# A change to a kernel

A Trainium2 kernel in Tile. Each change is traced through the code before it is run; then its result is given, and at the end why.

## The inputs

From the reference program:

~~~python
D_MODEL = 1024
BATCH = 1
SEQ = 256
DEPTH = 1
N_MIXERS = 2
D_RNN = 1280
LRU_BLOCKS = 16
LRU_BLOCK_W = D_RNN // LRU_BLOCKS
CONV_W = 4
LRU_C = 8.0
N_HEADS = 16
N_KV_HEADS = 4
HEAD_DIM = 64
GROUP = N_HEADS // N_KV_HEADS
WINDOW = 128
ATT_BLOCK = WINDOW
Q_DIM = N_HEADS * HEAD_DIM
KV_DIM = N_KV_HEADS * HEAD_DIM
QKV_DIM = Q_DIM + 2 * KV_DIM
N_GROUPS = 4
EXPERTS_PER_GROUP = 8
N_EXPERTS = N_GROUPS * EXPERTS_PER_GROUP
TOP_K = 2
D_EXPERT = 512
MOE_BLOCK = 128
ALPHA = (2 * DEPTH) ** 0.25
BETA = (8 * DEPTH) ** -0.25
LN_EPS = 1e-5
N_REC_LAYERS = (DEPTH + N_MIXERS - 1) // N_MIXERS
N_ATT_LAYERS = DEPTH // N_MIXERS
DEPTH_2 = 2
ALPHA_2 = (2 * DEPTH_2) ** 0.25
BETA_2 = (8 * DEPTH_2) ** -0.25
N_A = (DEPTH_2 + 1) // 2
N_B = DEPTH_2 // 2
D_FF = 2816
ML_HEADS = 4
ML_DQK = D_MODEL // (2 * ML_HEADS)
ML_DV = D_MODEL // ML_HEADS
ML_QK = ML_HEADS * ML_DQK
ML_PROJ = 2 * ML_QK + 2 * D_MODEL + 4 * ML_HEADS
CHUNK = 64
N_Q_HEADS = D_MODEL // HEAD_DIM
BLOCK = 128
def setup_inputs(seed=0):
    out = dict(first_inputs(seed))
    for name, value in second_inputs(seed + 1).items():
        if name != "x":
            out[name + "_2"] = value
    return out
def setup_inputs(seed=0):
    import zlib
    import numpy as np
    out = dict(_drawn_inputs(seed))
    spreads = {}
    factors = {'rec_conv_b': 2.821,
     'rec_b_r': 34.006,
     'rec_b_i': 26.102,
     'moe_b_group': 4.853,
     'moe_b_expert': 4.93,
     'ml_norm_g_2': 26.488,
     'at_sink_2': 31.648}
    for name, (base, spread) in spreads.items():
        noise = np.random.default_rng([zlib.crc32(name.encode()), seed]).standard_normal(out[name].shape)
        drawn = base * np.exp(spread * noise) if base else spread * noise
        out[name] = __import__('jax').numpy.asarray(drawn.astype(out[name].dtype))
    for name, factor in factors.items():
        out[name] = (out[name] * factor).astype(out[name].dtype)
    return out
~~~

## The kernel

This version passes the check below. Parts that the changes do not touch are left out, as marked.

~~~python
import math
from contextlib import ExitStack
import numpy as np
import concourse.bass as bass
import concourse.tile as tile
from concourse import mybir
F32 = mybir.dt.float32
F16 = mybir.dt.float16
I32 = mybir.dt.int32
AF = mybir.ActivationFunctionType
OP = mybir.AluOpType
AX = mybir.AxisListType.X
P = 128
S = 256
D = 1024
KD = D // P
NT = S // P
D_RNN = 1280
CT = D_RNN // P
BW = 80
N_EXP = 32
CAP = 32
D_EXP = 512
D_FF = 2816
NF = D_FF // P
H = 4
DV = 256
NQ = 16
HD = 64
EPS = 1e-5
ALPHA1 = 2.0 ** 0.25
ALPHA2 = 4.0 ** 0.25
WIN = 128
BIG = 1e30
SW = 256.0
SX = 16.0
SH = 4.0
SY = 4.0
CE = 2048
RAW = 2
GATE_PAIRS = [[kt for kt in range(CT)
# ... lines 42 to 44 left out
N_PAIRS = sum(len(x) for x in GATE_PAIRS)
GATE_M_PER_CHUNK = 5
GATE_COLS = max(sum(len(x) for x in GATE_PAIRS[m:m + GATE_M_PER_CHUNK])
                for m in range(0, CT, GATE_M_PER_CHUNK)) * P
class Stream:
# ... lines 50 to 52 left out
        self.live = {"s": [], "h": []}
# ... lines 54 to 62 left out
    def add(self, ap, cols, kind, pool="s"):
        self.chunks.append((ap, cols, kind, pool))
        return len(self.chunks) - 1
    def _slot(self, pool, c, dtype):
        live = self.live[pool]
        while live and live[0][1]:
            live.pop(0)
        if len(live) >= self.cap[pool]:
            return None
        live.append([c, False])
        if pool == "s":
            return self.spool.tile([P, CE], F32, tag="w", name=f"ws{c}")
        if dtype == F32:
            return self.hpool.tile([P, CE], F32, tag="wp", name=f"wm{c}")
        return self.hpool.tile([P, 2, CE], F16, tag="wp", name=f"wp{c}")
    def _free(self, pool, c):
        for e in self.live[pool]:
            if e[0] == c:
                e[1] = True
    def loads(self):
        while self.dma_at < len(self.chunks):
            c = self.dma_at
            ap, cols, kind, pool = self.chunks[c]
            if pool == "h" and any(x[2] != "raw" for x in self.chunks[self.prep_at:c]):
                return
            t = self.given.get(pool) if pool not in self.cap else self._slot(pool, c, F32)
            if t is None:
                return
            self.stage[c] = t
            if c == self.halves:
                self.nc.sync.dma_start(t[:, :cols // 2], ap[:, :cols // 2])
                self.nc.sync.dma_start(t[:, cols // 2:cols], ap[:, cols // 2:])
            else:
                self.nc.sync.dma_start(t[:, :cols], ap)
            self.dma_at += 1
    def give(self, name, ap):
        self.given[name] = ap
        self.loads()
# ... lines 101 to 126 left out
    def pump(self, n=1):
        self.loads()
        if not self.hold:
            for _ in range(n):
                if self.prep_at >= self.limit or not self.prep_one():
                    break
        self.loads()
    def get(self, c):
        while self.prep_at <= c:
            if not self.prep_one():
                raise RuntimeError(f"chunk {c} cannot be had")
        self.loads()
        if self.chunks[c][2] == "raw":
            return self.stage[c]
        return self.pair[c]
    def done(self, c):
        if self.chunks[c][2] == "raw":
            self.stage.pop(c, None)
            if self.chunks[c][3] in self.cap:
                self._free(self.chunks[c][3], c)
        else:
            self.pair.pop(c, None)
            self._free("h", c)
class Build:
    def __init__(self, tc, ins, out, ns=7, nh=7, stages=None):
        self.tc, self.nc, self.i, self.out = tc, tc.nc, ins, out
        self.ns, self.nh = ns, nh
        self.stages = stages
    def mm3(self, ps, w, x, first, last, swap=False):
        mm = self.nc.tensor.matmul
        wh, wl = w
        xh, xl = x
        a = ((wh, xh), (wl, xh), (wh, xl))
        for n, (l, r) in enumerate(a):
            mm(ps, l, r, start=first and n == 0, stop=last and n == 2)
    def run(self):
        with ExitStack() as ctx:
            tc, nc = self.tc, self.nc
            ctx.enter_context(tc.manual_schedule())
            self.cp = ctx.enter_context(tc.tile_pool(name="cp", bufs=1))
            self.act = ctx.enter_context(tc.tile_pool(name="act", bufs=1))
            sp = ctx.enter_context(tc.tile_pool(name="sp", bufs=self.ns))
            hp = ctx.enter_context(tc.tile_pool(name="hp", bufs=self.nh))
            self.pj = ctx.enter_context(tc.tile_pool(name="pj", bufs=4, space=bass.MemoryType.PSUM))
            self.po = ctx.enter_context(tc.tile_pool(name="po", bufs=1, space=bass.MemoryType.PSUM))
# ... lines 172 to 175 left out
    def bank(self, name):
        return self.pj.tile([P, 512], F32, tag="pj", name=name)
    def plan(self):
        st, i = self.st, self.i
        self.c = {}
        def seq(key, ap, kind):
            self.c[key] = [st.add(ap[n], ap.shape[-1], kind) for n in range(ap.shape[0])]
# ... lines 183 to 192 left out
        for q in range(N_EXP // 4):
            for m, h in (("w1", 0), ("w3", 0), ("w1", 1), ("w3", 1), ("w2", 0), ("w2", 1)):
                for e in range(4):
                    self.c["moe"][q, m, h, e] = st.add(i["moe_" + m][4 * q + e, h], CE, "raw",
                                                             first[n] if n < len(first) else
                                                             cyc[(n - len(first)) % len(cyc)])
                    n += 1
        st.halves = self.c["moe"][N_EXP // 4 - 1, "w2", 1, 3]
        self.moe_first, self.moe_last = self.c["moe"][0, "w1", 0, 0], len(st.chunks) - 1
        for f in range(4):
            if f == 0:
                self.c["ffn_in", f] = [st.add(i["ffn_in"][f][j], CE, "raw" if j < RAW else SW) for j in range(NF)]
            else:
                seq(("ffn_in", f), i["ffn_in"][f], SW)
            seq(("ffn_out", f), i["ffn_out"][f], SW)
# ... lines 208 to 213 left out
                seq("at_qkv", i["at_qkv"], SW)
                seq("at_out", i["at_out"], SW)
    def const_tile(self, shape, dtype, name):
        return self.cp.tile(shape, dtype, name=name)
    def consts(self):
        nc, i = self.nc, self.i
        self.st.loads()
        jp = self.const_tile([P, P], I32, "jp")
        nc.gpsimd.iota(jp, pattern=[[1, P]], base=0, channel_multiplier=-1)
        self.ident = self.const_tile([P, P], F32, "ident")
        nc.vector.tensor_scalar(self.ident, jp, 0.0, None, op0=OP.is_equal)
        self.jp = jp
        self.rp = self.const_tile([P, 9, CT], F32, "rp")
        nc.scalar.dma_start(self.rp, i["rec_par"])
        self.lnc = self.const_tile([P, 2, 8, KD], F32, "lnc")
        nc.scalar.dma_start(self.lnc, i["ln_col"])
        self.lns = self.const_tile([P, 2, 8, KD], F32, "lns")
        nc.vector.tensor_scalar(self.lns, self.lnc, SX, None, op0=OP.mult)
        self.mhalf = self.const_tile([P, 1], F32, "mhalf")
        nc.gpsimd.memset(self.mhalf, -0.5)
        self.gb = self.const_tile([64, 2], F32, "gb")
        nc.scalar.dma_start(self.gb, i["ml_gb"])
        self.sk = self.const_tile([P, NQ // 2, 4], F32, "sk")
        self.xa = self.act.tile([P, NT, D], F32, name="xa")
        nc.scalar.dma_start(self.xa, i["x_tok"])
        self.xhl = self.act.tile([P, CE], F32, name="xhl")
        xhl = self.xhl.bitcast(F16).rearrange("p (a k s) -> p a k s", a=2, k=KD)
        self.xh, self.xl = xhl[:, 0], xhl[:, 1]
        self.rr = self.act.tile([P, NT, D], F32, name="rr")
    def ln_rows(self, n):
        t = self.act.tile([P, 2, D], F32, tag="lnr", name=f"lnr{n}")
        self.nc.gpsimd.dma_start(t, self.i["ln_row"][n:n + 1].to_broadcast([P, 2, D]))
        self.lnr = t
    def rstd(self, out, var, eps):
        nc = self.nc
        nc.gpsimd.tensor_scalar_add(out, var, eps)
        nc.gpsimd.tensor_tensor(out, out, self.mhalf.to_broadcast(list(out.shape)), op=OP.pow)
    def ln_a(self, n, tt, src, rc):
        nc = self.nc
        r = self.rr[:, tt]
        mv = self.ln_stats(n, tt, r, [
            lambda h=h: nc.vector.scalar_tensor_tensor(r[:, h * 512:(h + 1) * 512], self.xa[:, tt, h * 512:(h + 1) * 512],
                                                       rc, src[h], op0=OP.mult, op1=OP.add) for h in range(2)])
        return r, mv
    def ln_stats(self, n, tt, r, make):
        nc = self.nc
        stt = self.act.tile([P, 2, 6], F32, tag="bst", bufs=2, name=f"bst{n}_{tt}")
        mv = self.act.tile([P, 3], F32, tag="mv", bufs=2, name=f"mv{n}_{tt}")
        for m in make:
            m()
        for h in range(2):
            nc.vector.bn_stats(stt[:, h], r[:, h * 512:(h + 1) * 512])
        nc.vector.bn_aggr(mv[:, 0:2], stt)
        return mv
    def ln_z(self, z, r, mv, eps):
        self.rstd(mv[:, 2:3], mv[:, 1:2], eps)
        for h in range(2):
            s = slice(h * 512, (h + 1) * 512)
            self.nc.vector.tensor_scalar(z[:, s], r[:, s], mv[:, 0:1], mv[:, 2:3], op0=OP.subtract, op1=OP.mult)
        return z
    def ln_t(self, n, tt, z, split=True, defer=False):
        nc = self.nc
        tab = self.lns if split else self.lnc
        xs = self.act.tile([P, KD, P], F32, tag="xs", bufs=2, name=f"xs{n}_{tt}")
        t0 = tt * P
        ps = [self.po.tile([P, 512], F32, tag=f"po{tt}{h}", name=f"lt{n}_{tt}{h}") for h in range(2)]
        def high(h):
            ks = slice(4 * h, 4 * h + 4)
            nc.scalar.activation(self.xh[:, ks, t0:t0 + P], xs[:, ks, :], AF.Copy)
        for h in range(2):
            for k in range(4):
                kk = 4 * h + k
                nc.tensor.transpose(ps[h][:, k * P:(k + 1) * P], z[:, kk * P:(kk + 1) * P], self.ident)
        for h in range(2):
            for k in range(4):
                kk = 4 * h + k
                src, g, b = ps[h][:, k * P:(k + 1) * P], tab[:, 0, n, kk:kk + 1], tab[:, 1, n, kk:kk + 1]
                if k == 3:
                    nc.scalar.activation(xs[:, kk, :], src, AF.Identity, scale=g, bias=b)
                else:
                    nc.vector.tensor_scalar(xs[:, kk, :], src, g, b, op0=OP.mult, op1=OP.add)
            if split and not defer:
                high(h)
        def lows():
            for h in range(2):
                ks = slice(4 * h, 4 * h + 4)
                nc.vector.tensor_tensor(self.xl[:, ks, t0:t0 + P], xs[:, ks, :], self.xh[:, ks, t0:t0 + P],
                                        op=OP.subtract)
        def both():
            high(0)
            high(1)
            lows()
        if defer:
            return xs, both
        if split:
            lows()
        return xs
    def ln_x(self, tt, z):
        nc = self.nc
        nc.gpsimd.tensor_tensor(self.xa[:, tt], z, self.lnr[:, 0], op=OP.mult)
        nc.gpsimd.tensor_tensor(self.xa[:, tt], self.xa[:, tt], self.lnr[:, 1], op=OP.add)
    def ln_final(self, tt, r, mv, eps):
        nc = self.nc
        self.rstd(mv[:, 2:3], mv[:, 1:2], eps)
        sl = [slice(h * 512, h * 512 + 512) for h in range(2)]
        for s in sl:
            nc.vector.scalar_tensor_tensor(r[:, s], r[:, s], mv[:, 0:1], self.lnr[:, 0, s], op0=OP.subtract, op1=OP.mult)
        for n, s in enumerate(sl):
            nc.vector.scalar_tensor_tensor(r[:, s], r[:, s], mv[:, 2:3], self.lnr[:, 1, s], op0=OP.mult, op1=OP.add)
            (nc.sync, nc.scalar)[n].dma_start(self.out[tt * P:(tt + 1) * P, s], r[:, s])
    def x3(self, k, ts=slice(0, S)):
        return self.xh[:, k, ts], self.xl[:, k, ts]
    def wpair(self, t, a, b):
        return t[:, 0, a:b], t[:, 1, a:b]
    def out_proj(self, n, key, yh, yl, nk, scale, alpha, fill, split=True, final=False, order=None, hooks={}):
        nc, st = self.nc, self.st
        ids = self.c[key]
        lead = min(6, nk - 1)
        po = [[self.po.tile([P, 512], F32, tag=f"po{t}{h}", name=f"po{n}_{t}{h}") for h in range(2)] for t in range(2)]
        used = {}
        def step(t, k):
            c = ids[k // 2]
            w = st.get(c)
            o = (k % 2) * D
            for h in range(2):
                self.mm3(po[t][h], (yh[:, k, t * P:(t + 1) * P], yl[:, k, t * P:(t + 1) * P]),
                         self.wpair(w, o + h * 512, o + h * 512 + 512), k == 0, k == nk - 1)
            used[c] = used.get(c, 0) + 1
            if used[c] == 4:
                st.done(c)
            if t == 0 or used[c] == 4:
                st.pump(2)
        rc, eps = alpha * scale, EPS * scale * scale
        if order is None:
            order = [(0, k) for k in range(lead)]
            for k in range(lead, nk):
                order += [(0, k), (1, k - lead)]
        for m, (t, k) in enumerate(order):
            if m in hooks:
                hooks[m]()
            if m == len(order) - 4:
                st.hold = True
            step(t, k)
        rest = [k for k in range(nk) if (1, k) not in order]
        r0, mv0 = self.ln_a(n, 0, po[0], rc)
        if final:
            self.ln_final(0, r0, mv0, eps)
            for k in rest:
                step(1, k)
            r1, mv1 = self.ln_a(n, 1, po[1], rc)
            self.ln_final(1, r1, mv1, eps)
            return
        z0 = self.ln_z(r0, r0, mv0, eps)
        for k in rest[:-2]:
            step(1, k)
        xs0 = self.ln_t(n, 0, z0, split)
        self.ln_x(0, z0)
        step(1, nk - 2)
        step(1, nk - 1)
        r1, mv1 = self.ln_a(n, 1, po[1], rc)
        z1 = self.ln_z(r1, r1, mv1, eps)
        fill(0, 0, xs0)
        st.hold = False
        st.pump(1)
        xs1 = self.ln_t(n, 1, z1, split)
        self.ln_x(1, z1)
        fill(0, 1, xs0)
        fill(1, 0, xs1)
        fill(1, 1, xs1)
    def rglru(self):
        nc, st, i = self.nc, self.st, self.i
        with ExitStack() as ctx:
            wk = ctx.enter_context(self.tc.tile_pool(name="rg", bufs=2))
            xc = wk.tile([P, CT, S], F32, bufs=1, name="xc")
            aa = wk.tile([P, CT, S], F32, bufs=1, name="aa")
            vv = wk.tile([P, CT, S], F32, bufs=1, name="vv")
            mm_ = wk.tile([P, CT, S], F32, bufs=1, name="mm_")
            self.ln_rows(0)
            self.router_consts()
            cw, cb, br, bi, lam = 0, 4, 5, 6, 7
            xw = st.get(self.c["x"][0]).rearrange("p (k s) -> p k s", k=KD)
            for h in range(2):
# ... lines 396 to 401 left out
            def proj(key, m, pump=True):
                c = self.c[key][m // 2]
                w = st.get(c)
                p = self.bank(f"pr{key}{m}")
                for k in range(KD):
                    a = ((m % 2) * KD + k) * P
                    self.mm3(p[:, :S], self.wpair(w, a, a + P), xp(k), k == 0, k == KD - 1)
                if m % 2:
                    st.done(c)
                    if pump:
                        st.pump(2)
                return p
            st.get(self.c["rec_in_r"][0])
            rp = self.rp
            g = wk.tile([P, 6, CT], F32, bufs=1, name="rgp")
# ... lines 417 to 424 left out
            xrp = [wk.tile([P, S + 4], F32, bufs=1, name=f"xrp{n}") for n in range(3)]
# ... lines 426 to 429 left out
            def gate(m):
                c = self.c["gates"][m // GATE_M_PER_CHUNK]
                w = st.get(c)
                n0 = sum(len(GATE_PAIRS[q]) for q in range(m - m % GATE_M_PER_CHUNK, m))
                p = self.bank(f"pg{m}")
                for gi in range(2):
                    cc = self.c["gates"][gi * 2 + m // GATE_M_PER_CHUNK]
# ... lines 437 to 444 left out
                tr = wk.tile([P, S], F32, name=f"tr{m}", tag="tr")
                ti = wk.tile([P, S], F32, name=f"ti{m}", tag="ti")
# ... lines 447 to 454 left out
            def conv(m, p):
                t = xrp[m % 3]
                nc.scalar.activation(t[:, 3:3 + S], p[:, :S], AF.Copy, scale=inv)
                x = xc[:, m]
                nc.vector.tensor_scalar(x, t[:, 0:S], rp[:, cw, m:m + 1], rp[:, cb, m:m + 1], op0=OP.mult, op1=OP.add)
                for k in range(1, 4):
                    nc.vector.scalar_tensor_tensor(x, t[:, k:k + S], rp[:, cw + k, m:m + 1], x, op0=OP.mult, op1=OP.add)
# ... lines 462 to 472 left out
            def gelu(m):
                gl[m] = wk.tile([P, S], F32, name=f"gl{m}", tag="tr")
                nc.scalar.activation(gl[m], ps.pop(m)[:, :S], AF.Gelu_apprx_tanh, scale=inv)
            yb = {}
            def mix(m):
                nc.vector.tensor_tensor(vv[:, m], vv[:, m], mm_[:, m], op=OP.mult)
                nc.vector.tensor_tensor_scan(vv[:, m], aa[:, m], vv[:, m], 0.0, op0=OP.mult, op1=OP.add)
                yb[m] = wk.tile([P, S], F32, name=f"yy{m}", tag="ti")
                nc.vector.scalar_tensor_tensor(yb[m], vv[:, m], 0.5 * SY, gl[m], op0=OP.mult, op1=OP.mult)
                nc.scalar.activation(yh[:, m], yb[m], AF.Copy)
            def low(m):
                nc.vector.tensor_tensor(yl[:, m], yb[m], yh[:, m], op=OP.subtract)
# ... lines 485 to 497 left out
            low(CT - 1)
            self.logits = self.bank("logits")
            self.xs = {}
            def fill(tt, part, xs):
                self.xs[tt] = xs
                if part == 1:
                    return
                for k in range(KD):
                    nc.tensor.matmul(self.logits[:, tt * 36:tt * 36 + 36], xs[:, k], self.wr[:, k], start=k == 0,
                                     stop=k == KD - 1)
            self.wr = self.act.tile([P, KD, 36], F32, name="wr")
            nc.scalar.dma_start(self.wr, i["moe_r"])
            self.out_proj(0, "rec_out", yh, yl, CT, SY * SW, ALPHA1, fill, split=False)
    def softplus(self, pool, z, shape, name):
        nc = self.nc
        t = [pool.tile(shape, F32, bufs=1, name=f"{name}{n}") for n in range(4)]
        self.log1pexp(t, z)
        nc.vector.scalar_tensor_tensor(t[3], z, 0.0, t[2], op0=OP.max, op1=OP.add)
        return t[3]
    def log1pexp(self, t, z):
        nc = self.nc
        V = nc.vector
# ... lines 520 to 529 left out
    def router_consts(self):
        nc = self.nc
        V = nc.vector
        T = lambda shape, name: self.cp.tile(shape, F32, name=name)
# ... lines 534 to 547 left out
    def router(self, wk):
        nc = self.nc
        T = lambda shape, name: wk.tile(shape, F32, bufs=1, name=name)
        V = nc.vector
        jf, jm, ones = self.jf, self.jm, self.ones
        L = T([P, NT, 36], "L")
        V.tensor_tensor(L, self.logits[:, :72].rearrange("p (t n) -> p t n", t=NT),
                        self.rb[:, None, :].to_broadcast([P, NT, 36]), op=OP.add)
        G = L[:, :, 0:4]
        def first_max(x, n, o, name):
            m, f, c = T([P, NT, 1], name + "m"), T([P, NT, 1], name + "f"), T([P, NT, n], name + "c")
            V.tensor_reduce(m, x, axis=AX, op=OP.max)
            for t in range(NT):
                V.scalar_tensor_tensor(c[:, t], x[:, t], m[:, t], jm[:, 0:n], op0=OP.is_equal, op1=OP.mult)
            V.tensor_reduce(f, c, axis=AX, op=OP.min)
            for t in range(NT):
                V.tensor_scalar(o[:, t], jm[:, 0:n], f[:, t], None, op0=OP.is_equal)
            return m
        go = T([P, NT, 4], "go")
        gm = first_max(G, 4, go, "g")
        M = T([P, 3, NT, 32], "M")
        X = T([P, NT, 32], "X")
# ... lines 570 to 576 left out
        V.tensor_tensor(M[:, 2], M[:, 0], M[:, 1], op=OP.add)
        p = self.bank("rank")
        nc.tensor.matmul(p[:, 0:32], self.tri, M[:, 2, 0], start=True, stop=True)
        nc.tensor.matmul(p[:, 32:64], ones, M[:, 2, 0], start=True, stop=False)
# ... lines 581 to 587 left out
        R = p[:, 0:64].rearrange("p (t e) -> p t e", t=NT)
# ... lines 589 to 593 left out
        slot = T([P, NT, 2], "slot")
# ... lines 595 to 599 left out
        def gates():
            gg = T([P, NT, 1], "gg")
            V.tensor_reduce(gg, ge, axis=AX, op=OP.add)
            V.reciprocal(gg, gg)
            V.tensor_scalar(gt[:, :, 0:1], gt[:, :, 1:2], 1.0, None, op0=OP.add)
            V.reciprocal(gt[:, :, 0:1], gt[:, :, 0:1])
            V.tensor_tensor(gt[:, :, 0:1], gt[:, :, 0:1], gg, op=OP.mult)
            V.tensor_tensor(gt[:, :, 1:2], gt[:, :, 1:2], gt[:, :, 0:1], op=OP.mult)
        def spill():
# ... lines 609 to 615 left out
            V.tensor_tensor(gov, gov, gov2, op=OP.add)
            pf = self.bank("flag")
            nc.tensor.matmul(pf[:, 0:1], ones, cnt, start=True, stop=True)
            flag = wk.tile([P, 1], I32, bufs=1, name="flag")
# ... lines 620 to 622 left out
    def moe(self, fill):
        nc, st, i = self.nc, self.st, self.i
        V = nc.vector
        with ExitStack() as ctx:
            wk = ctx.enter_context(self.tc.tile_pool(name="mo", bufs=2))
            flat = lambda t: t.rearrange("p a b -> p (a b)")
            acc = wk.tile([P, NT, D], F32, bufs=1, name="acc")
            yb = wk.tile([P, 2, D], F32, bufs=1, name="yb")
            hx = wk.tile([P, 4, D_EXP], F32, bufs=1, name="hx")
            slot, gt, gates, spill = self.router(wk)
            lnr = self.act.tile([P, 2, D], F32, tag="lnr", name="lnrw")
            for n, t in (("hx", flat(hx)), ("acc", flat(acc)), ("xhl", self.xhl), ("y", flat(yb)), ("r", flat(self.rr)),
                         ("lnr", flat(lnr))):
                st.give(n, t)
            nq = N_EXP // 4
            jq = self.jq
            sq = wk.tile([P, nq, NT, 2], F32, bufs=1, name="sq")
            for q in range(nq):
                V.tensor_scalar(sq[:, q], slot, float(-P * q), None, op0=OP.add)
            nc.scalar.dma_start(self.sk, i["at_sink"].to_broadcast([P, NQ // 2, 4]))
            def select(q):
                oh = wk.tile([P, NT, P], F32, name=f"oh{q}", tag="oh")
                og = wk.tile([P, NT, P], F32, name=f"og{q}", tag="og")
                t2 = wk.tile([P, NT, P], F32, name=f"ot{q}", tag="ot")
                for t in range(NT):
                    V.tensor_scalar(og[:, t], jq, sq[:, q, t, 0:1], None, op0=OP.is_equal)
                    V.tensor_scalar(t2[:, t], jq, sq[:, q, t, 1:2], None, op0=OP.is_equal)
                V.tensor_tensor(oh, og, t2, op=OP.add)
                xg = wk.tile([P, KD, P], F32, name=f"xg{q}", tag="xg")
                for h in range(2):
                    p = self.bank(f"xg{q}_{h}")
                    for k in range(4):
                        kk = 4 * h + k
                        for t in range(NT):
                            nc.tensor.matmul(p[:, k * P:(k + 1) * P], self.xa[:, t, kk * P:(kk + 1) * P], oh[:, t],
                                             start=t == 0, stop=t == NT - 1)
                    V.tensor_copy(xg[:, 4 * h:4 * h + 4], p.rearrange("p (k s) -> p k s", k=4))
                if q == 0:
                    gates()
                for t in range(NT):
                    V.tensor_scalar(og[:, t], og[:, t], gt[:, t, 0:1], None, op0=OP.mult)
                    V.scalar_tensor_tensor(og[:, t], t2[:, t], gt[:, t, 1:2], og[:, t], op0=OP.mult, op1=OP.add)
                p = self.bank(f"st{q}")
                for t in range(NT):
                    nc.tensor.transpose(p[:, t * P:(t + 1) * P], og[:, t], self.ident)
                sT = wk.tile([P, S], F32, name=f"sT{q}", tag="sT")
                nc.scalar.activation(sT, p[:, :S], AF.Copy)
                return xg, sT
            def quad_in(q, xg):
                hp = {}
                for m in ("w1", "w3"):
                    hp[m] = self.bank(f"h{m}{q}")
                for h in range(2):
                    for m in ("w1", "w3"):
                        ws = [st.get(self.c["moe"][q, m, h, e]) for e in range(4)]
                        for k in range(4):
                            for e in range(4):
                                r = slice(e * CAP, (e + 1) * CAP)
                                nc.tensor.matmul(hp[m][r, :], xg[:, 4 * h + k, r], ws[e][:, k * 512:(k + 1) * 512],
                                                 start=h == 0 and k == 0, stop=h == 1 and k == 3)
                        for e in range(4):
                            st.done(self.c["moe"][q, m, h, e])
                        st.loads()
                hd = hx[:, q % 2]
                nc.scalar.activation(hd, hp["w1"], AF.Silu)
                V.tensor_tensor(hd, hd, hp["w3"], op=OP.mult)
                return hd
            def quad_t(q, hd):
                p = self.bank(f"ht{q}")
                for k in range(4):
                    nc.tensor.transpose(p[:, k * P:(k + 1) * P], hd[:, k * P:(k + 1) * P], self.ident)
                hT = hx[:, 2 + q % 2].rearrange("p (k s) -> p k s", k=4)
                nc.scalar.activation(hT, p.rearrange("p (k s) -> p k s", k=4), AF.Copy)
                return hT
            def quad_out(q, hT, sT):
                yp = [self.po.tile([P, 512], F32, tag=f"po0{n}", name=f"yp{q}_{n}") for n in range(2)]
                for h in range(2):
                    ws = [st.get(self.c["moe"][q, "w2", h, e]) for e in range(4)]
                    if q == nq - 1 and h == 1:
                        steps = [[(e, k) for e in (0, 1)] for k in (0, 1)] + [[(2, 0)], [(2, 1), (3, 0)], [(3, 1)]]
                    else:
                        steps = [[(e, k) for e in range(4)] for k in range(2)]
                    for step in steps:
                        for n in range(2):
                            for e, k in step:
                                r = slice(e * CAP, (e + 1) * CAP)
                                nc.tensor.matmul(yp[n][r, :], hT[:, 2 * h + k, r],
                                                 ws[e][:, k * D + n * 512:k * D + n * 512 + 512],
                                                 start=h == 0 and k == 0, stop=h == 1 and k == 1)
                    for e in range(4):
                        st.done(self.c["moe"][q, "w2", h, e])
                    st.loads()
                y = yb[:, q % 2]
                for n in range(2):
                    nc.scalar.activation(y[:, n * 512:(n + 1) * 512], yp[n], AF.Copy)
                return y
            def combine_mm(q, y, sT, t, n):
                last = q == nq - 1
                c = self.po.tile([P, 512], F32, tag=f"po{1 - t if last else 1}{n}", name=f"cb{q}_{t}{n}")
                nc.tensor.matmul(c, sT[:, t * P:(t + 1) * P], y[:, n * 512:(n + 1) * 512], start=True, stop=True)
                return c
            def combine_add(c, t, n):
                s = slice(n * 512, (n + 1) * 512)
                V.tensor_tensor(acc[:, t, s], acc[:, t, s], c, op=OP.add)
            def combine(q, y, sT):
                for t in range(NT):
                    for n in range(2):
                        combine_add(combine_mm(q, y, sT, t, n), t, n)
            nxt = select(0)
            prev = None
            for q in range(nq):
                xg, sT = nxt
                hd = quad_in(q, xg)
                if q + 1 < nq:
                    nxt = select(q + 1)
                if prev:
                    combine(*prev)
                hT = quad_t(q, hd)
                if q == nq - 1:
                    st.limit = len(st.chunks)
                prev = (q, quad_out(q, hT, sT), sT)
                if q == 0:
                    V.tensor_scalar(acc, self.xa, ALPHA1, None, op0=OP.mult)
                    gov, flag = spill()
                    self.overflow(wk, acc, hx, yb, gov, flag)
                if q == 3:
                    self.ln_rows(1)
            st.hold = True
            c = {(t, n): combine_mm(*prev, t, n) for t in range(NT) for n in range(2)}
            stt = wk.tile([P, NT, 2, 6], F32, bufs=1, name="mst")
            mv = wk.tile([P, NT, 3], F32, bufs=1, name="mmv")
            def stat(t, n):
                combine_add(c[t, n], t, n)
                V.bn_stats(stt[:, t, n], acc[:, t, n * 512:(n + 1) * 512])
            def agg(t):
                V.bn_aggr(mv[:, t, 0:2], stt[:, t])
                self.rstd(mv[:, t, 2:3], mv[:, t, 1:2], EPS)
            def norm(t):
                for n in range(2):
                    s = slice(n * 512, (n + 1) * 512)
                    V.tensor_scalar(self.rr[:, t, s], acc[:, t, s], mv[:, t, 0:1], mv[:, t, 2:3], op0=OP.subtract,
                                    op1=OP.mult)
            stat(0, 0)
            stat(0, 1)
            agg(0)
            stat(1, 0)
            norm(0)
            stat(1, 1)
            agg(1)
            xs0, split0 = self.ln_t(1, 0, self.rr[:, 0], defer=True)
            norm(1)
            for part in range(RAW):
                fill(0, part, xs0)
            xs1, split1 = self.ln_t(1, 1, self.rr[:, 1], defer=True)
            for t in range(NT):
                self.ln_x(t, self.rr[:, t])
            split0()
            split1()
            for part in range(RAW):
                fill(1, part, xs1)
            st.hold = False
            st.pump(2)
    def overflow(self, wk, acc, hx, yb, gov, flag):
        nc, i = self.nc, self.i
        V = nc.vector
        n = nc.values_load(flag[0:1, 0:1], min_val=0, max_val=2 * S)
        with self.tc.If(n > 0):
            hT = yb[:, 1].rearrange("p (k s) -> p k s", k=4)
            sg = hx[:, 0, 0:S]
            g2 = wk.tile([P, NT, N_EXP], F32, bufs=1, name="ovg")
            wb = [hx[:, 1], hx[:, 3]]
            with self.tc.For_i(0, N_EXP, 1) as e:
                flat = {m: i["moe_" + m][bass.ds(e, 1)].rearrange("a h p c -> p (a h) c") for m in ("w1", "w3", "w2")}
                for f in range(4):
                    ps = self.bank(f"ovp{f}")
                    for n_, m in enumerate(("w1", "w3")):
                        for h in range(2):
                            src = flat[m][:, h, :].rearrange("p (k c) -> p k c", k=4)[:, :, f * P:(f + 1) * P]
                            nc.sync.dma_start(wb[h].rearrange("p (k c) -> p k c", k=4), src)
                        for t in range(NT):
                            for k in range(KD):
                                nc.tensor.matmul(ps[:, n_ * S + t * P:n_ * S + (t + 1) * P],
                                                 wb[k // 4][:, (k % 4) * P:(k % 4 + 1) * P], self.xs[t][:, k],
                                                 start=k == 0, stop=k == KD - 1)
                    nc.scalar.activation(sg, ps[:, :S], AF.Silu)
                    V.tensor_tensor(hT[:, f], sg, ps[:, S:], op=OP.mult)
                for nn in range(2):
                    ps = [self.bank(f"ovo{nn}{t}") for t in range(NT)]
                    for f in range(4):
                        nc.sync.dma_start(wb[f % 2], flat["w2"][:, f // 2, (f % 2) * D + nn * 512:(f % 2) * D + nn * 512 + 512])
                        for t in range(NT):
                            nc.tensor.matmul(ps[t], hT[:, f, t * P:(t + 1) * P], wb[f % 2], start=f == 0, stop=f == 3)
                    for t in range(NT):
                        s = slice(nn * 512, nn * 512 + 512)
                        V.scalar_tensor_tensor(acc[:, t, s], ps[t], gov[:, t, 0:1], acc[:, t, s], op0=OP.mult, op1=OP.add)
                V.tensor_copy(g2[:, :, 0:N_EXP - 1], gov[:, :, 1:N_EXP])
                V.tensor_copy(gov[:, :, 0:N_EXP - 1], g2[:, :, 0:N_EXP - 1])
    def ffn_fill(self, f):
        st = self.st
        self.__dict__.setdefault("jb", {})
        def fill(tt, part, xs):
            for j in range(2 * part, 2 * part + 2):
                w = st.get(self.c["ffn_in", f][j])
                if tt == 0:
                    self.jb[f, j] = self.bank(f"j{f}_{j}")
                for a in range(2):
                    self.ffn_mm(self.jb[f, j], w, a, slice(tt * P, (tt + 1) * P))
                if tt == 1:
                    st.done(self.c["ffn_in", f][j])
                    if j < 3:
                        st.pump(1)
        return fill
    def raw_fill(self, f):
        st = self.st
        self.__dict__.setdefault("jb", {})
        def fill(tt, j, xs):
            c = self.c["ffn_in", f][j]
            w = st.get(c)
            if tt == 0:
                self.jb[f, j] = self.bank(f"j{f}_{j}")
            for a in range(2):
                o = a * S + tt * P
                for k in range(KD):
                    b = (k * 2 + a) * P
                    self.nc.tensor.matmul(self.jb[f, j][:, o:o + P], w[:, b:b + P], xs[:, k], start=k == 0,
                                          stop=k == KD - 1)
            if tt == 1:
                st.done(c)
        return fill
    def ffn_mm(self, p, w, a, ts):
        for k in range(KD):
            o = (k * 2 + a) * P
            self.mm3(p[:, a * S + ts.start:a * S + ts.stop], self.wpair(w, o, o + P), self.x3(k, ts), k == 0,
                     k == KD - 1)
    def ffn(self, f, n, nfill, final=False):
        nc, st = self.nc, self.st
        with ExitStack() as ctx:
            wk = ctx.enter_context(self.tc.tile_pool(name=f"ff{f}", bufs=3))
            self.ln_rows(n)
            hh = wk.tile([P, NF, S], F16, bufs=1, name=f"hh{f}")
            hl = wk.tile([P, NF, S], F16, bufs=1, name=f"hl{f}")
            hv = {}
            def evac(j, p):
                inv = 1.0 / (SX if f == 0 and j < RAW else SX * SW)
                sg = wk.tile([P, S], F32, name=f"sg{f}_{j}", tag="sg")
                nc.scalar.activation(sg, p[:, :S], AF.Silu, scale=inv)
                hv[j] = wk.tile([P, S], F32, name=f"hv{f}_{j}", tag="hv")
                nc.vector.scalar_tensor_tensor(hv[j], p[:, S:], SH * inv, sg, op0=OP.mult, op1=OP.mult)
                if j:
                    split(j - 1)
            def split(j):
                nc.scalar.activation(hh[:, j], hv[j], AF.Copy)
                nc.vector.tensor_tensor(hl[:, j], hv[j], hh[:, j], op=OP.subtract)
            for j in range(NF):
# ... lines 877 to 880 left out
                w = st.get(c)
                p = self.bank(f"j{f}_{j}")
                for a in range(2):
                    self.ffn_mm(p, w, a, slice(0, S))
# ... lines 885 to 889 left out
    def ml_fill(self):
        st = self.st
        self.mb = {}
        def fill(tt, part, xs):
            ts = slice(tt * P, (tt + 1) * P)
            if tt == 0:
                for n in (0, 1) if part == 0 else (2, 3):
                    self.mb[n] = self.bank(f"mb{n}")
            if part == 0:
                c = self.c["ml_g"][0]
                w = st.get(c)
                for a in range(2):
                    for k in range(KD):
                        o = (k * 2 + a) * 64
                        self.mm3(self.mb[0][0:64, a * S + tt * P:a * S + (tt + 1) * P], self.wpair(w, o, o + 64),
                                 self.x3(k, ts), k == 0, k == KD - 1)
                if tt == 1:
                    st.done(c)
                    self.ml_gates()
            for m in (0, 1) if part == 0 else (2, 3, 4, 5):
                self.qk_mm(self.mb[1 + m // 2], m, ts, "ml_qk", tt == 1)
        return fill
    def ml_gates(self):
        V = self.nc.vector
        inv = 1.0 / (SX * SW)
        self.gz = self.act.tile([64, S], F32, name="gz")
        self.gi = self.act.tile([64, S], F32, name="gi")
        V.tensor_scalar(self.gz, self.mb[0][0:64, 0:S], inv, self.gb[:, 0:1], op0=OP.mult, op1=OP.add)
        V.tensor_scalar(self.gi, self.mb[0][0:64, S:2 * S], inv, self.gb[:, 1:2], op0=OP.mult, op1=OP.add)
        self.st.pump(1)
        self.st.hold = True
    def qk_mm(self, p, m, ts, key, last):
        st = self.st
        c = self.c[key][m // 2]
        w = st.get(c)
        b = (m % 2) * S
        for k in range(KD):
            o = ((m % 2) * KD + k) * P
            self.mm3(p[:, b + ts.start:b + ts.stop], self.wpair(w, o, o + P), self.x3(k, ts), k == 0, k == KD - 1)
        if last and m % 2:
            st.done(c)
            st.pump(1)
    def mlstm(self, n, nfill):
        nc, st, i = self.nc, self.st, self.i
        V = nc.vector
        inv = 1.0 / (SX * SW)
        with ExitStack() as ctx:
            wk = ctx.enter_context(self.tc.tile_pool(name="ml", bufs=2))
            self.ln_rows(n)
            one = lambda shape, name, dtype=F32: wk.tile(shape, dtype, bufs=1, name=name)
# ... lines 940 to 955 left out
            def scan(out, a, b, op0, op1):
                V.tensor_tensor_scan(out[0:32], a[0:32], b[0:32], 0.0, op0=op0, op1=op1)
                V.tensor_tensor_scan(out[32:64, ::-1], a[32:64, ::-1], b[32:64, ::-1], 0.0, op0=op0, op1=op1)
# ... lines 959 to 970 left out
            st.pump(1)
            pk = self.bank("mk6")
            for m in (6, 7):
                self.qk_mm(pk, m, slice(0, S), "ml_qk", True)
            evac(kT[:, 2:4], pk, ks)
            def tok_proj(h, j):
                c = self.c["ml_vo"][2 * h + j]
                w = st.get(c)
                p = self.bank(f"vo{h}{j}")
                for t in range(NT):
                    for k in range(KD):
                        self.mm3(p[:, t * DV:(t + 1) * DV], self.x3(k, slice(t * P, (t + 1) * P)),
                                 self.wpair(w, k * DV, (k + 1) * DV), k == 0, k == KD - 1)
                st.done(c)
                st.pump(2)
                return p
# ... lines 987 to 989 left out
            def emit_v(h):
                p = tok_proj(h, 0)
                vE[h] = wk.tile([P, NT, DV + 1], F32, name=f"vE{h}", tag="vE")
                nc.gpsimd.memset(vE[h][:, :, DV:DV + 1], 1.0)
                nc.scalar.activation(vE[h][:, :, 0:DV], p.rearrange("p (t d) -> p t d", t=NT), AF.Copy, scale=inv)
            def emit_w(h):
                pm = self.bank(f"pm{h}")
                for d in range(2):
                    r = 32 * d + h
                    nc.tensor.matmul(pm[:, d * S:(d + 1) * S], self.ident[0:64, r:r + 1].to_broadcast([64, P]), mm,
                                     start=True, stop=True)
                ps = self.bank(f"ps{h}")
                for s in range(NT):
                    nc.tensor.matmul(ps[:, s * S:(s + 1) * S], kT[:, h, s * P:(s + 1) * P], qT[:, h], start=True,
                                     stop=True)
                w = wk.tile([P, 2, 3, P], F32, name=f"W{h}", tag="W")
                W[h] = w
                for d in range(2):
                    r = 32 * d + h
                    b = d * S
                    full = (0, 1) if d == 0 else (1, 0)
                    for t in range(NT):
                        V.scalar_tensor_tensor(w[:, d, t], pm[:, b + t * P:b + (t + 1) * P], bc(t, r), hiF[:, d],
# ... lines 1013 to 1016 left out
                for d in range(2):
                    for t in range(NT):
                        V.tensor_tensor(w[:, d, t], w[:, d, t], ps[:, t * S + t * P:t * S + t * P + P], op=OP.mult)
                    s, tt = (0, 1) if d == 0 else (1, 0)
                    V.tensor_tensor(w[:, d, 2], w[:, d, 2], ps[:, s * S + tt * P:s * S + tt * P + P], op=OP.mult)
            def emit_o(h):
                p = tok_proj(h, 1)
                o = wk.tile([P, NT, DV], F32, name=f"og{h}", tag="og")
                nc.scalar.activation(o, p.rearrange("p (t d) -> p t d", t=NT), AF.Tanh, scale=0.5 * inv)
                for t in range(NT):
                    V.scalar_tensor_tensor(o[:, t], o[:, t], 1.0, ng[:, h * DV:(h + 1) * DV], op0=OP.add, op1=OP.mult)
                og[h] = o
            def emit_pv(h, alt=False):
                w, v = W[h], vE[h]
                pv = {}
                for t in range(NT):
                    for d in range(2):
                        if alt:
                            p = self.bank(f"pv{h}{t}{d}")
                        else:
                            p = self.po.tile([P, 512], F32, tag=f"po{t}{d}", name=f"pv{h}{t}{d}")
                        both = (t == 1 and d == 0) or (t == 0 and d == 1)
                        nc.tensor.matmul(p[:, 0:DV + 1], w[:, d, t], v[:, t], start=True, stop=not both)
                        if both:
# ... lines 1041 to 1043 left out
            def emit_h(h, pv):
                hn = wk.tile([P, NT, DV], F32, name=f"hn{h}", tag="hn")
                st6 = wk.tile([P, NT, 6], F32, name=f"ms{h}", tag="ms")
                mv = wk.tile([P, NT, 2], F32, name=f"mv{h}", tag="mvh")
                rs = wk.tile([P, NT], F32, name=f"rs{h}", tag="rsh")
                dn = wk.tile([P, NT, 2], F32, name=f"dn{h}", tag="dn")
# ... lines 1050 to 1067 left out
            def emit_y(h, hn):
                p = self.bank(f"my{h}")
                for k in range(2):
                    for t in range(NT):
                        nc.tensor.transpose(p[:, k * S + t * P:k * S + (t + 1) * P], hn[:, t, k * P:(k + 1) * P],
                                            self.ident)
                pr = p.rearrange("p (k s) -> p k s", k=2)
                s = slice(2 * h, 2 * h + 2)
                nc.scalar.activation(yh[:, s], pr, AF.Copy, scale=0.5 * SY)
                V.scalar_tensor_tensor(yl[:, s], pr, 0.5 * SY, yh[:, s], op0=OP.mult, op1=OP.subtract)
            emit_v(0)
            pc = self.bank("pcols")
            for n_, src in ((0, bb), (2, gg)):
                for t in range(NT):
# ... lines 1082 to 1101 left out
    def at_fill(self):
        self.ab = {}
        def fill(tt, part, xs):
            ts = slice(tt * P, (tt + 1) * P)
            for m in range(4 * part, 4 * part + 4):
                if tt == 0 and m % 2 == 0:
                    self.ab[m // 2] = self.bank(f"ab{m}")
                self.qk_mm(self.ab[m // 2], m, ts, "at_qkv", tt == 1)
        return fill
    def attention(self, n, nfill):
        nc, st, i = self.nc, self.st, self.i
        V = nc.vector
        inv = 1.0 / (SX * SW)
        NPR = NQ // 2
        with ExitStack() as ctx:
            wk = ctx.enter_context(self.tc.tile_pool(name="at", bufs=2))
            self.ln_rows(n)
            one = lambda shape, name, dtype=F32: wk.tile(shape, dtype, bufs=1, name=name)
# ... lines 1120 to 1126 left out
            nv = wk.tile([P, 2, 3 * P], F32, tag="abt", name="nv")[:, 0]
# ... lines 1128 to 1132 left out
            def evac_qk(dst, p, scale):
                nc.scalar.activation(dst, p.rearrange("p (h s) -> p h s", h=2), AF.Copy, scale=scale)
# ... lines 1135 to 1138 left out
            def q_proj(m2):
                p = self.bank(f"aq{m2}")
                for m in range(2 * m2 + 2, 2 * m2 + 4):
                    self.qk_mm(p, m, slice(0, S), "at_qkv", True)
                evac_qk(qT[:, 2 * m2:2 * m2 + 2], p, qs)
            def v_proj():
                c = self.c["at_qkv"][5]
                w = st.get(c)
                p = self.bank("av")
                for t in range(NT):
                    for k in range(KD):
                        self.mm3(p[:, t * S:(t + 1) * S], self.x3(k, slice(t * P, (t + 1) * P)),
                                 self.wpair(w, k * S, (k + 1) * S), k == 0, k == KD - 1)
                st.done(c)
                st.pump(2)
                nc.scalar.activation(vv, p.rearrange("p (t d) -> p t d", t=NT), AF.Copy, scale=inv)
            def heads(pr):
                kt, x = divmod(pr, 4)
                return 8 * kt + x, 8 * kt + 4 + x
            E_, R_, PT = {}, {}, {}
            def score(pr):
                kt = pr // 4
                if pr % 2:
                    e = self.act.tile([P, D], F32, tag="xs", bufs=2, name=f"ae{pr}")
                else:
                    e = self.rr[:, pr // 2 % 2]
                e = e.rearrange("p (t a s) -> p t a s", t=NT, a=2)
                sm = wk.tile([P, 6, 4], F32, name=f"asm{pr}", tag="asm", bufs=4)
                bt = wk.tile([P, 2, 3 * P], F32, name=f"abt{pr}", tag="abt")
# ... lines 1168 to 1170 left out
                for a in range(2):
                    ps[a] = self.po.tile([P, 512], F32, tag=f"po{pr % 2}{a}", name=f"asc{pr}{a}")
# ... lines 1173 to 1192 left out
            DG = {}
            def diag(pr):
                sm = R_.pop(pr)
                V.tensor_tensor(sm[:, 4], sm[:, 4], sm[:, 3], op=OP.add)
                V.reciprocal(sm[:, 5], sm[:, 4])
                dg = wk.tile([P, 4, P], F32, name=f"adg{pr}", tag="adg")
                for c in range(4):
                    V.tensor_scalar(dg[:, c], self.ident, sm[:, 5, c:c + 1], None, op0=OP.mult)
                DG[pr] = dg
            def turn(pr):
                e, dg = E_.pop(pr), DG.pop(pr)
                for a in range(2):
                    p = self.bank(f"apt{pr}{a}")
                    for s in range(NT):
                        for t in range(NT):
                            nc.tensor.matmul(p[:, s * S + t * P:s * S + (t + 1) * P], e[:, t, a, s * P:(s + 1) * P],
                                             dg[:, 2 * t + a], start=True, stop=True)
                    x = wk.tile([P, NT, S], F32, name=f"apT{pr}{a}", tag="apT", bufs=4)
                    nc.scalar.activation(x, p.rearrange("p (s t) -> p s t", s=NT), AF.Copy)
                    PT[pr, a] = x
            AO = {}
            def av(pr):
                kt = pr // 4
                p = self.bank(f"ao{pr}")
                for a in range(2):
                    g = 2 * kt + a
                    for s in range(NT):
                        nc.tensor.matmul(p[a * HD:(a + 1) * HD, :S], vv[:, s, g * HD:(g + 1) * HD], PT[pr, a][:, s],
                                         start=s == 0, stop=s == NT - 1)
                nc.scalar.activation(oh[:, pr], p[:, :S], AF.Copy, scale=SY)
                AO[pr] = p
            def low(pr):
                V.scalar_tensor_tensor(ol[:, pr], AO.pop(pr)[:, :S], SY, oh[:, pr], op0=OP.mult, op1=OP.subtract)
# ... lines 1226 to 1242 left out
            def tail(n_):
# ... lines 1244 to 1249 left out
                elif n_ == 1:
                    turn(NPR - 1)
                    av(NPR - 2)
                    low(NPR - 2)
                else:
                    av(NPR - 1)
                    low(NPR - 1)
            self.out_proj(n, "at_out", oh, ol, KD, SY * SW, ALPHA2, nfill,
                          hooks={0: lambda: tail(0), 2: lambda: tail(1), 5: lambda: tail(2)})
    def body(self):
        self.rglru()
        self.moe(self.raw_fill(0))
        self.ffn(0, 2, self.ml_fill())
        self.mlstm(3, self.ffn_fill(1))
        self.ffn(1, 4, self.ffn_fill(2))
        self.ffn(2, 5, self.at_fill())
        self.attention(6, self.ffn_fill(3))
        self.ffn(3, 7, None, final=True)
def tiles(w, cols=P):
    k, m = w.shape
    return w.reshape(k // P, P, m // cols, cols).transpose(2, 1, 0, 3)
def pack2(t):
    n, p, k, c = t.shape
    return t.reshape(n // 2, 2, p, k, c).transpose(0, 2, 1, 3, 4).reshape(n // 2, p, 2 * k * c)
def rows2(w):
    k, m = w.shape
    return w.reshape(k // (2 * P), 2, P, m).transpose(0, 2, 1, 3).reshape(k // (2 * P), P, 2 * m)
def cols_of(v):
    return v.reshape(-1, P).T
# ... lines 1279 to 1349 left out
def kernel(**inputs):
    import concourse.bacc as bacc
    from concourse.bass_utils import run_bass_kernel_spmd
    arrays = layout(**inputs)
    nc = bacc.Bacc("TRN2", target_bir_lowering=False, num_devices=1)
    ins = {n: nc.dram_tensor("in_" + n, a.shape, mybir.dt.from_np(a.dtype), kind="ExternalInput").ap()
           for n, a in arrays.items()}
    out = nc.dram_tensor("out_0_dram", (S, D), F32, kind="ExternalOutput").ap()
    with tile.TileContext(nc) as tc:
        Build(tc, ins, out).run()
    r = run_bass_kernel_spmd(nc, [{"in_" + n: a for n, a in arrays.items()}], core_ids=[0])
    return r.results[0]["out_0_dram"].reshape(1, S, D)
~~~

## The check

Each version is built for the chip and then run in the instruction-level simulator with its race detector on. The run must end, and the outputs must be finite and agree with the reference within bounds. A version can fail by a data race, a semaphore race, a deadlock, NaN or inf, wrong values, a read of memory that it has not written, or a refusal by the build. The simulator fills memory that was never written with NaN and refuses most reads of bytes that still belong to an earlier tile. Tile gives a tile its slot at its first write; tiles of one tag take their slots in the order in which the code first writes them, while other ready work may be reordered; a deadlock over slots is found when the kernel is built. The race detector takes semaphore waits and drains, with what follows from them, as order. Queue order serves between TensorE's matmuls and transposes, except in the row-tile case below; on another engine it does not order a compute instruction's write after an earlier compute instruction's read, whatever the distance. It also counts as data races, when nothing orders them, two engines on one PSUM bank and 32-partition quadrant, reads included; two matmuls from different row tiles of one tiling mode into one bank and quadrant; and two Pool instructions in which different Q7 cores both read or both write the same 16 partitions, the cores being counted from each operand's start partition. A wait on an engine's compute instruction covers its earlier compute instructions. Most reads of SBUF or PSUM bytes last written under another tensor's name are refused, padding included.

## Change 1, to the kernel above

~~~diff
--- before.py
+++ after.py
@@ -288,7 +288,7 @@
             for k in range(4):
                 kk = 4 * h + k
                 src, g, b = ps[h][:, k * P:(k + 1) * P], tab[:, 0, n, kk:kk + 1], tab[:, 1, n, kk:kk + 1]
-                if k == 3:
+                if k == 3 or defer and k == 1:
                     nc.scalar.activation(xs[:, kk, :], src, AF.Identity, scale=g, bias=b)
                 else:
                     nc.vector.tensor_scalar(xs[:, kk, :], src, g, b, op0=OP.mult, op1=OP.add)
@@ -717,8 +717,10 @@
                     nc.scalar.activation(y[:, n * 512:(n + 1) * 512], yp[n], AF.Copy)
                 return y
             def combine_mm(q, y, sT, t, n):
-                last = q == nq - 1
-                c = self.po.tile([P, 512], F32, tag=f"po{1 - t if last else 1}{n}", name=f"cb{q}_{t}{n}")
+                if q == nq - 1 and t == 1:
+                    c = self.bank(f"cb{q}_{t}{n}")
+                else:
+                    c = self.po.tile([P, 512], F32, tag=f"po1{n}", name=f"cb{q}_{t}{n}")
                 nc.tensor.matmul(c, sT[:, t * P:(t + 1) * P], y[:, n * 512:(n + 1) * 512], start=True, stop=True)
                 return c
             def combine_add(c, t, n):
@@ -767,13 +769,14 @@
             agg(0)
             stat(1, 0)
             norm(0)
+            xs0, split0 = self.ln_t(1, 0, self.rr[:, 0], defer=True)
             stat(1, 1)
             agg(1)
-            xs0, split0 = self.ln_t(1, 0, self.rr[:, 0], defer=True)
             norm(1)
-            for part in range(RAW):
+            fill(0, 0, xs0)
+            xs1, split1 = self.ln_t(1, 1, self.rr[:, 1], defer=True)
+            for part in range(1, RAW):
                 fill(0, part, xs0)
-            xs1, split1 = self.ln_t(1, 1, self.rr[:, 1], defer=True)
             for t in range(NT):
                 self.ln_x(t, self.rr[:, t])
             split0()
~~~

### Trace

1. Hunks, in order.
   - `ln_t`: the condition becomes `k == 3 or defer and k == 1`. With `defer` set, column blocks k=1 and k=3 of each half (kk = 1, 3, 5, 7) go to ScalarE. It touches `xs` and tags `po{tt}{h}`.
   - `combine_mm`: for q=7, t=1 the output takes a `pj` bank instead of tag `po0n`. All other calls use `po1n`.
   - `moe` tail: `ln_t(1, 0, ...)` moves ahead of `stat(1, 1)`, and `ln_t(1, 1, ...)` moves between `fill(0, 0, xs0)` and `fill(0, 1, xs0)`.

2. Is the new ScalarE operation legal? It is `activation(xs[:, kk, :], src, AF.Identity, scale=g, bias=b)`, the form already used for k=3. `g` and `b` are `[P, 1]` columns of `self.lns`, and source and output are fp32 [128,128]. It computes in·g + b, equal to the `tensor_scalar` mult/add it replaces. The values agree.

3. Can ScalarE and VectorE now collide on one bank? For h=0 the readers of `po00` run V, S, V, S. The Trainium skill's PSUM page says that reads against reads on one bank and quadrant also collide. Tile's bank tracking serialises any same-bank pair of two engines within a tensor, so the alternation costs extra waits. Each wait points back in code order: k=1 waits on k=0, k=2 on k=1, k=3 on k=2. No cycle forms.

4. Who reads `xs` afterwards? `fill` matmuls read `xs[:, k]`; `both()` reads it through `high(0)`, `high(1)` and `lows()`. These are tracked accesses of the same tile, and all eight blocks are written, four by each engine. `split0()` and `split1()` still follow both `ln_t` calls.

5. PSUM space: `pj` has 4 banks and the four `po` tags one each, 8 in total. No new tag or pool appears, and `bank` gives [P, 512] fp32, one 2 KiB bank.

6. Does the `pj` ring run dry? First-write order near the end is `xg7_0`, `xg7_1`, `st7`, `hw17`, `hw37`, `ht7`, `cb7_10`, `cb7_11`, `j0_0`, `j0_1`. In rotation, with `hw17` at slot a: `hw37` a+1, `ht7` a+2, `cb7_10` a+3, `cb7_11` a, `j0_0` a+1, `j0_1` a+2.
   - `cb7_11` needs `hw17` released: its last reader is the Silu activation in `quad_in(7)`.
   - `j0_0` needs `hw37` released by the `hd` multiply; `j0_1` needs `ht7` released by the copy to `hT`.
   - The next tile, `j0_2`, takes a+3, freed by `stat(1, 0)`.
   All those readers precede their waiter in code, so at most two `cb` and two `j` banks are live.

7. The `po` tags. `cb7_00` and `cb7_01` take `po10`, `po11` after the q=6 combine adds, as before. `ln_t(1, 0)` takes `po00`, `po01`. Previously these held c[1, n], which forced `stat(1, 1)` first; now their last tile is `yp7_n`, released by the `AF.Copy` in `quad_out`. Thus the moved call need not wait for `stat(1, 1)`. `ln_t(1, 1)` takes `po10`, `po11`, last read by `stat(0, 0)` and `stat(0, 1)`, both earlier.

8. Are the inputs ready at the moved calls? `ln_t(1, 0)` transposes `self.rr[:, 0]`, written by `norm(0)` on the preceding line, after `agg(0)`. `ln_t(1, 1)` reads `rr[:, 1]` from `norm(1)`, still ahead of it. `norm(1)` needs `agg(1)`, which needs both `stat(1, ...)` calls; all remain in order.

9. Queue cycle between PE and VectorE? PE order: four combine matmuls, transposes 0, fill(0,0), transposes 1, fill(0,1). VectorE order: stats, `norm(0)`, affine 0, `stat(1,1)`, `norm(1)`, affine 1. Affine 0 waits on transposes 0, which wait on `norm(0)`. fill(0,0) waits on affine 0; transposes 1 wait on `norm(1)`. Every edge points backwards, and `stat(1,1)` needs only a matmul issued before transposes 0.

10. Does splitting the fill loop disturb accumulation or the stream? `raw_fill` finishes each k=0..7 group before the next, and the interposed transposes write `po10`/`po11`, other banks. Set bits and data in `j0_0` stay. `st.get` still goes part 0 then part 1, and `ln_t` never touches `st`; `RAW` = 2 makes `range(1, RAW)` exactly part 1. `prep_one` is left out, but the sequence of calls into the stream is identical.

11. The `xs` ring has 2 buffers. `xs1_0` and `xs1_1` replace the two layer-0 tiles, whose last readers are in `overflow`, well before. Nothing else of that tag is written between.

12. Weighing: the riskiest new access is `ln_t(1, 0)` writing `po00`/`po01` before `stat(1, 1)`. It is closed by `c = self.bank(f"cb{q}_{t}{n}")`, which moves t=1 out of those tags. No fault was found; the forecast is that the version passes.

Verdict before the run: it passes the check (chance of passing: 93 in 100).

### Result

The version passed the check.

## Why change 1 passed

A near version deadlocked:

~~~text
DeadlockException: Deadlock detected!
Tile lt1_01_3260 (needed by I-3265, InstMatmult from kernel.py::286) is waiting for a slot of tag 'po01' of pool 'po' (bufs=1); all of that tag's slots are held by cb7_11_3243.
Tile ws219_3365 (needed by I-3366, InstDMACopy from kernel.py::96) is waiting for a slot of tag 'w' of pool 'sp' (bufs=7); all of that tag's slots are held by ws212_3151, ws213_3153, ws214_3171, ws215_3227, ws216_3229, ws217_3231, ws218_3233.
If the tiles on a line above must be live at the same time, raise bufs= for their tag or give some of them another tag.
  line 1359, in kernel: with tile.TileContext(nc) as tc:
~~~

From that version to this one:

~~~diff
--- before.py
+++ after.py
@@ -718,6 +718,8 @@
                 return y
             def combine_mm(q, y, sT, t, n):
-                last = q == nq - 1
-                c = self.po.tile([P, 512], F32, tag=f"po{1 - t if last else 1}{n}", name=f"cb{q}_{t}{n}")
+                if q == nq - 1 and t == 1:
+                    c = self.bank(f"cb{q}_{t}{n}")
+                else:
+                    c = self.po.tile([P, 512], F32, tag=f"po1{n}", name=f"cb{q}_{t}{n}")
                 nc.tensor.matmul(c, sT[:, t * P:(t + 1) * P], y[:, n * 512:(n + 1) * 512], start=True, stop=True)
                 return c
~~~

The change moves `ln_t(1, 0, ...)` ahead of `stat(1, 1)`, so `lt1_00` and `lt1_01` ask for tags `po00` and `po01` (the `po` pool has `bufs=1`) before the last combine add has run. Under the old tag `po{1 - t if last else 1}{n}`, the t=1 outputs `cb7_10` and `cb7_11` sat in exactly those slots.

The near version shows what then happens. `stat(1, 0)` comes before the moved call and frees `cb7_10`, but `cb7_11` is read only by `stat(1, 1)`, now emitted after it. The message names that pair: `lt1_01` waits for `po01`, held by `cb7_11`. The affine steps of `ln_t(1, 0)` stand in front of `stat(1, 1)` on VectorE and wait for the transposes, so the wait closes on itself. The second message line, `ws219` waiting on tag `w`, is likely a consequence.

The line that keeps it right is `c = self.bank(f"cb{q}_{t}{n}")` for q=7, t=1. `po00` and `po01` then last held `yp7_0` and `yp7_1`, released by the copies in `quad_out`. The t=0 outputs stay in `po10` and `po11`, freed by `stat(0, 0)` and `stat(0, 1)` before `ln_t(1, 1, ...)`. The `pj` ring takes the two extra tiles because earlier users have finished. The slot rule comes from the message and the stated check.

On a chip. No chip run of this version is shown, and a pass in the simulator leaves that open.

The trace in hindsight. The forecast was right. Step 7 decided it: the tags `po00` and `po01` no longer hold c[1, n], so the moved call need not wait for `stat(1, 1)`. Step 9 supplied the queue order that would otherwise make the cycle.

Step 6 is false in its list "`xg7_0`, `xg7_1`, `st7`, `hw17`": `quad_t(6)` writes `ht6` after `select(7)`, so `ht6` stands between `st7` and `hw17`. Counting from `hw17` on, its slots are still right.

The pass settles for the checker the bank alternation in step 3 and the ring in step 6. Step 10 noted `prep_one` as left out and did not rest on it.

To carry over. When a call that takes a one-buffer tag is moved earlier under `tc.manual_schedule()`, check that the previous tile of that tag has its last reader emitted before the new place; if not, and that reader stands on its engine behind work that waits for the call, a cure is to give that tile another tag, as the t=1 combine outputs have here, or to raise `bufs=` where there is room.
